# A change to a kernel

A Trainium2 kernel in Tile. Each change is traced through the code before it is run; then its result is given, and at the end why.

## The inputs

From the reference program:

~~~python
D_MODEL = 1024
BATCH = 1
SEQ = 1024
DEPTH = 4
N_MIXERS = 3
EPS = 1e-6
N_A = (DEPTH + 2) // 3
N_B = (DEPTH + 1) // 3
N_C = DEPTH // 3
HG_HEADS = 8
HG_DK = D_MODEL // HG_HEADS
HG_DV = D_MODEL // HG_HEADS
HG_CHUNK = 64
HG_IN = 4 * D_MODEL
SW_HEADS = 16
SW_KV_HEADS = 4
SW_GROUP = SW_HEADS // SW_KV_HEADS
SW_DH = 64
SW_WINDOW = 128
SW_BLOCK = 128
SW_QW = SW_HEADS * SW_DH
SW_KVW = SW_KV_HEADS * SW_DH
SW_IN = 2 * SW_QW + 2 * SW_KVW
ROPE_THETA = 10000.0
POS_OFFSET_MAX = 4096
GD_QK_HEADS = 8
GD_V_HEADS = 16
GD_DK = 128
GD_DV = 128
GD_CONV = 4
GD_CHUNK = 64
GD_QKW = GD_QK_HEADS * GD_DK
GD_VW = GD_V_HEADS * GD_DV
GD_QKV = 2 * GD_QKW + GD_VW
GD_IN = GD_QKV + GD_VW + 2 * GD_V_HEADS
kernel_name = 'hybrid_hgrn2_swa_sink_gdn_interleaved'
~~~

The reference program's inputs, by name, type and shape:

~~~text
x: float32 [1, 1024, 1024]
c: float32 [1, 1024]
positions: int32 [1, 1024]
hgrn_lb: float32 [4, 1024]
ada_w: float32 [4, 1024, 3072]
ada_b: float32 [4, 3072]
norm_g: float32 [4, 1024]
hg_in_w: float32 [2, 1024, 4096]
hg_out_w: float32 [2, 1024, 1024]
hg_onorm: float32 [2, 128]
sw_in_w: float32 [1, 1024, 2560]
sw_out_w: float32 [1, 1024, 1024]
sw_qnorm: float32 [1, 64]
sw_knorm: float32 [1, 64]
sw_sinks: float32 [1, 16]
gd_in_w: float32 [1, 1024, 6176]
gd_out_w: float32 [1, 2048, 1024]
gd_conv_w: float32 [1, 4, 4096]
gd_a_log: float32 [1, 16]
gd_dt_bias: float32 [1, 16]
gd_onorm: float32 [1, 128]
~~~

## The kernel

This version passes the check below. Parts that the changes do not touch are left out, as marked.

~~~python
import math
from contextlib import ExitStack, nullcontext
import numpy as np
import concourse.bass as bass
import concourse.tile as tile
from concourse import mybir
from concourse.masks import make_identity
from concourse._compat import with_exitstack
F32 = mybir.dt.float32
F32R = mybir.dt.float32r
BF16 = mybir.dt.bfloat16
I32 = mybir.dt.int32
# ... lines 13 to 17 left out
P = 128
T = 1024
D = 1024
KT = D // P
HT = 512
NC = HT // P
EPS = 1e-6
RSQRT_MAGIC = float(0x5F3759DF)
RAW, WB = 3, 4
NB = {"n_acc": 1, "n_sq": 2}
GB = {"k": 5, "q": 4, "kt": 4, "v": 4, "tmp": 2, "tb": 4, "of": 2, "f256": 4, "ot": 1}
SB = {"q": 2, "tmp": 4, "qhi": 2, "pth": 2, "sm": 2, "zs": 2, "of": 3}
EO, EW, EV = 60, 150, 300
PRH, PRS, PR = 150, 200, (150, 150)
# ... lines 32 to 34 left out
AO = ((2, True), (0, True), 0, D, (3, True), (1, True))
ZL = ((2, 1), (3, 0)), ((3, 1), (4, 0)), ((4, 1), (5, 0)), ((5, 1), (6, 0)), ((6, 1),), ((7, 0),), ((7, 1),), ()
def drain(g):
    for _ in g:
        pass
def chain(*gs):
    for g in gs:
        yield from g
def take(g, n):
    for _ in range(n):
        c = next(g, None)
        if c is None:
            return
        yield c
def weave(tc, *streams):
    live = [[g, tot, b, e - b, b, pr] for g, tot, b, e, pr in streams]
    while live:
        s = min(live, key=lambda x: x[4])
        if s[5]:
            with tc.high_priority(offset=s[5]):
                c = next(s[0], None)
        else:
            c = next(s[0], None)
        if c is None:
            live.remove(s)
        else:
            s[4] += c * s[3] / s[1]
class Trunk:
    def __init__(self, ctx, tc, ins):
        self.ctx, self.tc, self.nc, self.ins = ctx, tc, tc.nc, ins
        pool = lambda name, bufs=1, **k: ctx.enter_context(tc.tile_pool(name=name, bufs=bufs, **k))
        self.const = pool("const")
        self.big = pool("big")
        self.wp = pool("wp")
        self.adap = pool("adap")
        self.sm = pool("sm")
        self.ps = pool("ps", space=PSUM)
        self.np_, self.pb, self.pw, self.pe = 0, 3, 0, 0
        self.dram = pool("dram", space=bass.MemoryType.DRAM)
        self.xd = self.dram.tile([D, T], F32, name="xd")
        self.od = [self.dram.tile([D * (1 + n), T], F32, name=f"od{n}") for n in range(2)]
        self.pd = self.dram.tile([D, T], F32, name="pd")
        self.zd = self.dram.tile([2 * D, T], F32, name="zd")
        self.hhi, self.hlo = [None, None], [None, None]
# ... lines 79 to 81 left out
    def hslot(self, name):
        return self.big.tile([P, KT, HT], F32R, name=name, tag="h", bufs=4)
    def xslot(self, name, dt=F32):
        return self.big.tile([P, KT, HT], dt, name=name, tag="x", bufs=2)
    def open_x(self, hf):
        self.x[hf] = self.xslot(f"x{hf}")
    def early(self, g, pe=0):
        self.pw, self.pe = EW, pe
        with self.tc.high_priority(offset=EO):
            drain(g)
        self.pw = self.pe = 0
    def open_norm(self):
        self.nst = ExitStack()
        self.np = self.nst.enter_context(self.tc.tile_pool(name="np", bufs=1, reuse_waits="tile", side="right"))
    def spill_x(self, hf):
        sl = slice(hf * HT, (hf + 1) * HT)
        self.nc.sync.dma_start(self.xd.rearrange("(k p) t -> p k t", p=P)[:, :, sl], self.x[hf])
    def fill_x(self, hf):
        sl = slice(hf * HT, (hf + 1) * HT)
        self.open_x(hf)
        self.nc.sync.dma_start(self.x[hf], self.xd.rearrange("(k p) t -> p k t", p=P)[:, :, sl])
    def burst(self):
        return self.tc.high_priority(offset=BURST)
# ... lines 105 to 114 left out
        return self.ps.tile([P, HT], F32, name=name, tag=tag, bufs=bufs)
    def proj_ps(self, name):
        self.np_ = (self.np_ + 1) % self.pb
        return self.psum("ta" if self.np_ == 2 else "proj", name, 1 if self.np_ == 2 else 2)
    def rsqrt(self, x, n, tag, pool=None):
        nc, pool = self.nc, pool or self.sm
        y = pool.tile([P, n], F32, name="rs_y", tag=tag + "y", bufs=2)
        t = pool.tile([P, n], F32, name="rs_t", tag=tag + "t", bufs=2)
        nc.vector.tensor_scalar(y.bitcast(I32), x.bitcast(I32), -0.5, RSQRT_MAGIC, ALU.mult, ALU.add)
        for _ in range(3):
            nc.vector.scalar_tensor_tensor(t, y, -0.5, x, ALU.mult, ALU.mult)
# ... lines 126 to 137 stand in the diff
        with self.tc.high_priority(offset=self.pw):
            nc.sync.dma_start(raw, src)
            if scale is None:
                nc.scalar.copy(hi, raw)
                nc.vector.tensor_tensor(lo, raw, hi.bitcast(F32), ALU.subtract)
            else:
                nc.scalar.activation(hi, raw, AF.Copy, scale=scale)
                nc.vector.scalar_tensor_tensor(lo, raw, scale, hi.bitcast(F32), ALU.mult, ALU.subtract)
            n = self.tc.cur_priority
        self.tc.cur_priority = n + self.pw
        return hi, lo
    def load_cols(self, w, c0, scale=None):
# ... lines 150 to 155 stand in the diff
    def mm3(self, out, a, b, start, stop):
        mm = self.nc.tensor.matmul
        mm(out, a[0], b[0], start=start, stop=False)
        mm(out, a[0], b[1], start=False, stop=False)
        self.mm = mm(out, a[1], b[0], start=False, stop=stop)
    def setup(self, tmp):
        nc, const, ins = self.nc, self.const, self.ins
        self.ident = const.tile([P, P], F32, name="ident")
        make_identity(nc, self.ident)
# ... lines 165 to 167 left out
        rows = tmp.tile([96, P], F32, name="rows")
# ... lines 169 to 173 left out
        brows = tmp.tile([96, P], F32, name="brows")
        nc.sync.dma_start(brows, ins["ada_b"].rearrange("l (k p) -> (l k) p", p=P))
        self.par = const.tile([P, 96], F32, name="par")
        pt = self.psum("tr", "par_ps", 1)
        nc.tensor.transpose(pt[:, :75], rows[:75, :], self.ident[:75, :75])
        nc.tensor.transpose(pt[:, 128:224], brows, self.ident[:96, :96])
# ... lines 180 to 185 left out
        m = tmp.tile([P, 8], F32, name="lb_m")
        e = tmp.tile([P, 4, 8], F32, name="lb_e")
        s = tmp.tile([P, 8], F32, name="lb_s")
# ... lines 189 to 207 left out
    def conv_taps(self, sp):
# ... lines 209 to 211 left out
        pt = self.psum("tr", "taps_ps", 1)
        nc.tensor.transpose(pt[:, :P], rows, self.ident)
# ... lines 214 to 237 left out
    def load_x(self, sp, hf):
# ... lines 239 to 243 left out
        for c in range(NC):
            tt, ts = hf * NC + c, slice(c * P, (c + 1) * P)
            xt = sp.tile([P, D], F32, name="x_in", tag="x_in", bufs=3)
            nc.sync.dma_start(xt, x[tt * P:(tt + 1) * P, :])
            sq = sp.tile([P, D], F32, name="x_sq", tag="x_sq", bufs=1)
            nc.scalar.activation(sq, xt, AF.Square, accum_out=ssq[:, c:c + 1])
            for g in range(2):
                pt = self.proj_ps("x_ps")
                for k in range(4):
                    nc.tensor.transpose(pt[:, k * P:(k + 1) * P], xt[:, (4 * g + k) * P:(4 * g + k + 1) * P], self.ident)
                dst = self.x[hf][:, 4 * g:4 * g + 4, ts]
                src = pt.rearrange("p (k t) -> p k t", k=4)
                (nc.scalar.copy if n % 2 else nc.vector.tensor_copy)(dst, src)
                n += 1
        return ssq
# ... lines 259 to 274 stand in the diff
        pi = sp.tile([8, P], I32, name="pos_i", tag="pos_i", bufs=1)
        pf = sp.tile([8, P], F32, name="pos_f", tag="pos_f", bufs=1)
        nc.sync.dma_start(pi, ins["positions"].rearrange("o (n p) -> (o n) p", p=P))
        nc.vector.tensor_copy(pf, pi)
        pt = self.psum("tr", "pos_ps", 1)
        nc.tensor.transpose(pt[:, :8], pf, self.ident[:8, :8])
        pos = sp.tile([P, 8], F32, name="pos", tag="pos", bufs=1)
# ... lines 282 to 286 left out
        ang = tmp("ang")
        nc.vector.tensor_tensor(ang, pos[:, :, None].to_broadcast([P, 8, 32]), invf[:, None, :].to_broadcast([P, 8, 32]), ALU.mult)
        n_ = tmp("rev")
        big = 12582912.0
# ... lines 291 to 298 left out
        cs = tmp("cs")
# ... lines 300 to 307 left out
        for nm, sc in (("sw_qnorm", 0.125), ("sw_knorm", 1.0)):
# ... lines 309 to 315 left out
            for a in range(2):
                o = slice(a * 32, a * 32 + 32)
# ... lines 318 to 321 left out
            self.rope.append(self.dram.tile([P, 1024], F32, name="rope_" + nm))
            nc.gpsimd.dma_start(self.rope[-1], cs_)
    def ada_first(self, i, sp, steps):
        nc = self.nc
        w = self.ins["ada_w"][i].rearrange("(k p) n -> p k n", p=P)
        for part, pe in steps:
            wk = self.hslot("ada_w0").bitcast(F32)
# ... lines 329 to 331 left out
            if pe:
                pr = self.psum("lev", "ada_row", 2)
                for k in range(KT):
                    nc.tensor.matmul(pr[0:1, :], self.cT[:, k:k + 1], wk[:, k, :], start=k == 0, stop=k == KT - 1)
                acc = acc[0:1, :]
                nc.scalar.copy(acc, pr[0:1, :])
            else:
                for k in range(KT):
# ... lines 340 to 347 left out
    def ada(self, i, parts):
# ... lines 349 to 352 left out
        for part in parts:
            acc = self.adap.tile([P, HT], F32, name="ada_acc", tag="acc", bufs=1)
            for k in range(KT):
                wt = self.wp.tile([P, HT], F32, name="ada_w", tag="raw", bufs=RAW)
# ... lines 357 to 359 left out
            at = self.wp.tile([P, HT], F32, name="ada_t", tag="raw", bufs=RAW)
            nc.vector.transpose(at, acc)
            nc.vector.tensor_reduce(red[:, part - p0, :], at.rearrange("p (j r) -> p j r", r=32), AX.X, ALU.add)
            if part == parts[-1]:
# ... lines 364 to 366 left out
                for m in range(4):
                    ms = slice(m * 32, (m + 1) * 32)
# ... lines 369 to 372 left out
    def ada_cols(self, i, part, acc):
# ... lines 374 to 377 left out
        c0 = part * 4
        nc.vector.tensor_tensor(self.mod[:, i, c0:c0 + 4], pm[:, 0:4], self.adab[:, i * 24 + c0:i * 24 + c0 + 4], ALU.add)
        if part in (2, 3):
            self.scales(i, c0 - 8, 4)
# ... lines 382 to 388 left out
    def norm_stats(self, hf, ssq=None):
        nc = self.nc
        x = self.x[hf]
        tmp = lambda name: self.np.tile([P, HT], F32, name=name, tag=name, bufs=NB[name])
        ms = self.sm.tile([P, NC], F32, name="n_ms", tag="n_ms", bufs=2)
        if ssq is None:
            acc = tmp("n_acc")
            for k in range(KT):
                if k == 0:
                    nc.scalar.activation(acc, x[:, k, :], AF.Square)
                else:
                    sq = tmp("n_sq")
# ... lines 401 to 406 left out
        nc.vector.tensor_scalar(ms, ssq, 1.0 / D, EPS, ALU.mult, ALU.add)
# ... lines 408 to 413 left out
    def norm_apply(self, i, hf, rb):
        nc = self.nc
        x = self.x[hf]
        self.hhi[hf], self.hlo[hf] = self.hslot("hhi"), self.hslot("hlo")
        hhi, hlo = self.hhi[hf], self.hlo[hf]
        for k in range(KT):
            t = self.psum("lev", "n_t", 2)
            G, S = self.gcol[:, i, k:k + 1], self.shift(i, k)
# ... lines 422 to 425 left out
    def proj_fm(self, w, c0, evac, halves=(0, 1)):
        w = self.pre.pop(c0, None) or self.load_cols(w, c0)
        for hf in halves:
            ps = self.proj_ps("proj_ps")
# ... lines 430 to 438 left out
    def rest(self, i, w_out, ks, os, hf, scale=None):
        ws = [[self.load_w(w_out[k * P:(k + 1) * P, a * HT:(a + 1) * HT], scale) for a in range(2)] for k in ks]
# ... lines 441 to 448 left out
    def gdn(self, i, side):
        nc, ins = self.nc, self.ins
        w_in = ins["gd_in_w"][0].rearrange("(k p) n -> p k n", p=P)
        st = ExitStack()
        gp = st.enter_context(self.tc.tile_pool(name="gdn", bufs=1, reuse_waits="tile"))
        U, H, C = 8, 16, 8
        bufs = GB
# ... lines 456 to 460 left out
        raw = self.wp.tile([P, HT], F32, name="w_raw", tag="raw", bufs=RAW)[:, :KT * 32].rearrange("p (k n) -> p k n", k=KT)
# ... lines 462 to 533 left out
        def conv(dd, hf, ps, ct, out):
            xs = gp.tile([P, HT + 3], F32, name="gd_xs", tag="xs", bufs=2)
# ... lines 536 to 550 left out
            with self.tc.issue_after(last.ins):
                drain(take(self.last, self.parts))
# ... lines 553 to 566 left out
        def proj_kq(u, dd, halves=((0, 1),)):
# ... lines 568 to 602 left out
        def proj_v(u, dd):
            for a in range(2):
                def ev(hf, ps):
                    vT = tl("tb")
                    conv(dd, hf, ps, 16 + 2 * u + a, vT)
                    pt = trans(vT, "vtr_ps")
                    v = dd["v"][a, hf] = tl("v")
                    for c in range(NC):
                        cs = slice(c * P, (c + 1) * P)
                        nc.scalar.activation(v[:, cs], pt[:, cs], AF.Copy, scale=dd["ir"][:, hf * NC + c:hf * NC + c + 1])
                yield from self.proj_fm(w_in, 2 * D + (2 * u + a) * P, ev)
        def proj_z(u, dd, halves=(0, 1)):
            for a in range(2):
                def ev(hf, ps):
                    th = tl("tb")
                    nc.scalar.activation(th, ps, AF.Tanh, scale=0.5)
                    nc.vector.scalar_tensor_tensor(th, th, 1.0, ps, ALU.add, ALU.mult)
                    nc.sync.dma_start(place(self.zd, 2 * u + a, hf), th)
                yield from self.proj_fm(w_in, 4 * D + (2 * u + a) * P, ev, halves)
        def inverse(u, dd):
# ... lines 623 to 684 left out
            lo, up = slice(0, 64), slice(64, 128)
# ... lines 686 to 703 left out
            nc.scalar.copy(Z[R[1], :, 0:32], za[R[1]])
# ... lines 705 to 708 left out
            self.apart([lambda g=g, q=q: nc.tensor.matmul(z[q, g % 8, :], uv[lo, g, up], Z[lo, g, :], start=True, stop=True)
                       for n in range(8) for g, q in ((n, up), (n + 8, lo))])
            for b in (0, 1):
                nc.gpsimd.tensor_copy(uv[R[b], :, R[b]], Uc[R[b]])
            nc.scalar.copy(Z[up, 0:8], z[up])
            nc.vector.tensor_copy(Z[up, 8:16], z[lo])
            yield 2200
            z = bank("z_ps", 64)
            self.apart([lambda g=g, q=q: nc.tensor.matmul(z[q, g % 8, :], Z[up, g, :], uv[up, g, up], start=True, stop=True)
                       for n in range(8) for g, q in ((n + 8, up), (n, lo))])
            nc.scalar.copy(uv[lo, 0:8, up], z[lo])
            nc.vector.tensor_copy(uv[lo, 8:16, up], z[up])
# ... lines 721 to 739 left out
        def scan(u, dd):
            S = None
            f256 = lambda name: gp.tile([P, 256], F32, name="gd_" + name, tag="f256", bufs=bufs["f256"])
            hd = [slice(a * P, (a + 1) * P) for a in range(2)]
            for n in range(C):
# ... lines 745 to 748 left out
                cs = slice(c * P, (c + 1) * P)
                po = self.psum("o", "w_ps", 1)
                qse = None
                if S is not None:
# ... lines 753 to 757 left out
                    for a in range(2):
                        h = 2 * u + a
                        nc.vector.scalar_tensor_tensor(y[:, hd[a]], pks[:, hd[a]], col(ned, h, n), dd["v"][a, hf][:, cs], ALU.mult, ALU.add)
                        nc.scalar.activation(qse[:, hd[a]], pks[:, 256 + a * P:256 + (a + 1) * P], AF.Copy, scale=col(ed, h, n))
                wg, ws = f256("wg"), f256("ws")
                for a in range(2):
                    rhs = y[:, hd[a]] if S is not None else dd["v"][a, hf][:, cs]
                    nc.tensor.matmul(po[:, hd[a]], dd["u"][a, hf][:, cs], rhs, start=True, stop=True)
                    nc.scalar.activation(ws[:, hd[a]], po[:, hd[a]], AF.Copy, scale=col(dd["gw"], a, n))
                    yield 220
                if n < C - 1:
                    pS = self.psum("ta", "S_ps", 1)
                    nc.tensor.matmul(pS[:, 0:256], dd["kt"][hf][:, cs], ws, start=True, stop=True)
                    Sn = gp.tile([P, 256], F32, name="gd_S", tag="S", bufs=2)
                    for a in range(2):
                        if S is None:
                            nc.vector.tensor_copy(Sn[:, hd[a]], pS[:, hd[a]])
                        else:
                            nc.vector.scalar_tensor_tensor(Sn[:, hd[a]], S[:, hd[a]], col(edl, 2 * u + a, n), pS[:, hd[a]], ALU.mult, ALU.add)
                    S = Sn
                    yield 430
                for a in range(2):
                    nc.scalar.activation(wg[:, hd[a]], po[:, hd[a]], AF.Copy, scale=col(dd["gm"], a, n))
                    nc.tensor.matmul(po[:, 256 + a * P:256 + (a + 1) * P], dd["qk"][a, hf][:, cs], wg[:, hd[a]], start=True, stop=True)
                    yield 220
                if qse is not None:
# ... lines 784 to 789 left out
                if c == NC - 1:
                    yield from finish(u, dd, hf, ot, ms)
        w_out, od, on = ins["gd_out_w"][0], self.od[1], self.par[:, 74:75]
        ds = [dict() for _ in range(U)]
        self.parts = 4
        self.early(chain(proj_kq(0, ds[0], ((0,),)), proj_z(1, ds[1], (0,)), proj_z(2, ds[2], (0,))), EV)
        drain(self.last)
        self.spill_x(1)
        decays()
        drain(proj_kq(0, ds[0], ((1,),)))
        weave(self.tc, (inverse(0, ds[0]), 34300, 0, 0.85, 100),
              (chain(proj_z(0, ds[0], (1,)), proj_v(0, ds[0]), proj_z(1, ds[1], (1,)), proj_kq(1, ds[1])), 62400, 0, 1, 0))
        self.pb = 2
        for u in range(U):
            cs = [proj_z(x, ds[x], hv) for x, *hv in ZL[u]]
            tot = 10400 * sum(len(z) - 1 for z in ZL[u])
            if u + 2 < U:
                cs.append(proj_kq(u + 2, ds[u + 2]))
                tot += 20800
            if u + 1 < U:
                cs.append(proj_v(u + 1, ds[u + 1]))
                tot += 20800
            st_ = [(scan(u, ds[u]), 18000, 0, 1, PR[0])]
            if u + 1 < U:
                st_.append((inverse(u + 1, ds[u + 1]), 34300, 0, 1, PR[1]))
            else:
                self.fill_x(0)
                cs += [self.out_load(od, 0, KT, 0, gp, "tmp", 2, (self.zd, "tb", bufs["tb"])), self.out_mm(i, w_out, 0, KT, 0, on), self.out_load(od, 0, KT, 1, gp, "tmp", 2, (self.zd, "tb", bufs["tb"]))]
                tot += 41600
            weave(self.tc, *st_, (chain(*cs), tot, 0, 1, 0), (take(side, NS[2]), NS[2], 0, 1, 0))
        drain(side)
        st.close()
        st = ExitStack()
        tp = st.enter_context(self.tc.tile_pool(name="gdo", bufs=1, reuse_waits="tile"))
        self.fill_x(1)
        yield chain(self.out_mm(i, w_out, 0, KT, 1, on), self.out_load(od, KT, KT, 0, tp, "o_in", 3, (self.zd, "o_z", 3)),
                    self.out_mm(i, w_out, KT, KT, 0, on), self.out_load(od, KT, KT, 1, tp, "o_in", 3, (self.zd, "o_z", 3)))
        yield self.out_mm(i, w_out, KT, KT, 1, on)
        st.close()
        self.pb = 3
    def hgrn2(self, i, side):
        j = i // 3
        w_in = self.ins["hg_in_w"][j].rearrange("(k p) n -> p k n", p=P)
        w_out, od, on = self.ins["hg_out_w"][j], self.od[0], self.par[:, 72 + j:73 + j]
        st = ExitStack()
# ... lines 835 to 841 stand in the diff
            def ev_q(hf, ps):
                sg = tl("tmp")
                nc.scalar.activation(sg, ps, AF.Sigmoid)
                d["q", hf] = mp.tile([P, NG, 48], F32, name="hg_q", tag="q", bufs=bufs["q"])
                gr = lambda x: x.rearrange("p (g t) -> p g t", g=NG)
                nc.vector.tensor_tensor(d["q", hf][:, :, :32], gr(ps), gr(sg), ALU.mult)
            def ev_f(hf, ps):
                f, kg, qf, k0 = tl("f"), tl("kg"), tl("qf"), tl("k0")
                nc.scalar.activation(f, ps, AF.Sigmoid)
                nc.scalar.activation(k0, ps, AF.Sigmoid, scale=-1.0)
                if i:
                    om, lb = self.omlb[:, h:h + 1], self.lb[:, h:h + 1]
                    nc.vector.tensor_scalar(f, f, om, lb, ALU.mult, ALU.add)
                    nc.vector.tensor_scalar(k0, k0, om, None, ALU.mult)
                f2, k2, g2 = (x.rearrange("p (n b) -> p n b", b=2) for x in (f, k0, kg))
                nc.scalar.copy(g2[:, :, 1], k2[:, :, 1])
                nc.vector.tensor_tensor(g2[:, :, 0], k2[:, :, 0], f2[:, :, 1], ALU.mult)
                q = d["q", hf]
                qv = q[:, :, :32].rearrange("p g (n b) -> p g n b", b=2)
                fv, wv = (x.rearrange("p (g n b) -> p g n b", g=NG, b=2) for x in (f, qf))
                nc.vector.tensor_tensor(q[:, :, 32:], qv[:, :, :, 1], fv[:, :, :, 1], ALU.mult)
                nc.vector.tensor_tensor(wv[:, :, :, 0], qv[:, :, :, 0], fv[:, :, :, 0], ALU.mult)
                nc.vector.tensor_tensor(wv[:, :, :, 1], q[:, :, 32:], fv[:, :, :, 0], ALU.mult)
                d["f", hf], d["kg", hf], d["qf", hf], d["k0", hf] = f, kg, qf, k0
            def ev_z(hf, ps):
                sg = tl("tmp")
                nc.scalar.activation(sg, ps, AF.Sigmoid)
                d["zs", hf] = tl("zs")
                nc.vector.tensor_tensor(d["zs", hf], ps, sg, ALU.mult)
            for p in parts:
                yield from self.proj_fm(w_in, "qfvz".index(p) * D + h * P, {"q": ev_q, "f": ev_f, "z": ev_z}[p], halves)
# ... lines 873 to 887 stand in the diff
            h, hf, z = pend.pop()
            rows = (slice(h * P, (h + 1) * P), slice(hf * HT, (hf + 1) * HT))
            t = tl("tmp")
            nc.sync.dma_start(t, self.pd[rows])
            nc.vector.tensor_tensor(v4(z, "c b"), v4(t, "b c"), v4(z, "c b"), ALU.mult)
            nc.sync.dma_start(od[rows], z)
# ... lines 894 to 900 stand in the diff
                def products(*xks):
                    pl = self.psum("lev", "lev_ps", 2)[:, :192 * len(xks)].rearrange("p (n t) -> p n t", t=192)
                    def mm(n, c, g):
                        (x, k), gs = xks[n], slice(g * 32, (g + 1) * 32)
                        return nc.tensor.matmul(pl[gs, n, c * 48:(c + 1) * 48], k[:, c * P + g * 32:c * P + (g + 1) * 32], x[:, 4 * c + g, :], start=True, stop=True)
                    self.tied([lambda n=n, c=c, g=g: mm(n, c, g) for n in range(len(xks)) for c in range(NC) for g in range(4)])
                    return pl
                fv = f.rearrange("p (n b) -> p n b", b=2)
                F = mp.tile([P, HT // 2], F32, name="hg_F", tag="hg_F", bufs=2)
                nc.vector.tensor_tensor(F, fv[:, :, 0], fv[:, :, 1], ALU.mult)
                for l in (1, 3, 5):
                    j = 1 << l
                    nq = HT // (4 * j)
                    qv, kv = (x.rearrange("p (n b j) -> p n b j", b=4, j=j) for x in (qf, kg))
# ... lines 915 to 917 left out
                    X = mp.tile([P, NC * 7 * 32], F32, name="hg_X", tag="hg_X", bufs=bufs["X"])[:, :nq * nx * j]
                    xv = X.rearrange("p (n b j) -> p n b j", b=nx, j=j)
                    nc.scalar.copy(xv[:, :, 0:3, :], qv[:, :, 1:4, :])
                    nc.vector.tensor_tensor(xv[:, :, 3:5, :], qv[:, :, 2:4, :], bc(1, 3, 2), ALU.mult)
                    nc.vector.tensor_tensor(xv[:, :, nx - 1, :], xv[:, :, 4, :], bc(1, 2, 1)[:, :, 0, :], ALU.mult)
                    if j < 32:
                        xg = X.rearrange("p (g t) -> p g t", g=NG)
                        pl = products((xg, kg), (q, k0)) if l == 1 else products((xg, kg))
# ... lines 926 to 935 left out
                    else:
                        for g in range(4):
                            gs = slice(g * 32, (g + 1) * 32)
                            nc.gpsimd.tensor_copy(at[gs, :, gs], A[gs].rearrange("p (c t) -> p c t", c=NC))
                        pl = self.psum("lev", "lev_ps", 2).rearrange("p (c b t) -> p c b t", c=NC, t=32)
                        def mm(c, k, g, x, b):
                            return nc.tensor.matmul(pl[g * 32:(g + 1) * 32, c, b], kg[:, c * P + k * 32:c * P + (k + 1) * 32], xv[:, c, x, :], start=True, stop=True)
                        self.tied([lambda c=c, m=m: mm(c, *m) for c in range(NC) for m in (
                            (0, 3, slice(6, 7), slice(3, 4)), (0, 0, slice(0, 4, 3), slice(1, 3)),
                            (1, 1, slice(1, 5, 3), slice(2, 4)), (2, 2, slice(2, 3), slice(3, 4)))])
                        for k, g, b0, b1 in ((0, 0, 1, 3), (1, 1, 2, 4), (2, 2, 3, 4), (0, 3, 3, 4)):
                            nc.scalar.copy(at[k * 32:(k + 1) * 32, :, b0 * 32:b1 * 32], pl[g * 32:(g + 1) * 32, :, b0:b1, :].rearrange("p c b t -> p c (b t)"))
# ... lines 948 to 955 left out
                    Fn = mp.tile([P, nq], F32, name="hg_F", tag=f"hg_F{l}", bufs=2)
# ... lines 957 to 960 left out
                for c in range(NC):
                    cs = slice(c * P, (c + 1) * P)
                    nc.tensor.transpose(pt[:, cs], kg[:, cs], self.ident)
                yield 436
                kht = tl("kht")
                nc.scalar.copy(kht, pt)
                po = self.psum("o", "o_ps", 1)
                ssq = mp.tile([P, NC], F32, name="hg_ssq", tag="hg_ssq", bufs=2)
                on = tl("tmp")
                for c in range(NC):
                    cs = slice(c * P, (c + 1) * P)
                    if S is not None:
                        nc.tensor.matmul(po[:, cs], qf[:, cs], S, start=True, stop=False)
                    nc.tensor.matmul(po[:, cs], at[:, c, :], v[:, c, :], start=S is None, stop=True)
                    yield 436
# ... lines 976 to 982 stand in the diff
                            nc.vector.scalar_tensor_tensor(Sn, S, F[:, c:c + 1], pS[:, :P], ALU.mult, ALU.add)
                        S = Sn
                        yield 218
                    nc.scalar.activation(on[:, cs], po[:, cs], AF.Square, accum_out=ssq[:, c:c + 1])
                ms = mp.tile([P, NC], F32, name="hg_ms", tag="hg_ms", bufs=2)
                nc.vector.tensor_scalar(ms, ssq, 1.0 / P, EPS, ALU.mult, ALU.add)
                r = self.rsqrt(ms, NC, "hg", mp)
                if h < HA:
                    nc.vector.tensor_tensor(v4(on, "b c"), v4(po, "c b"), r[:, :, None, None].to_broadcast([P, NC, 4, 32]), ALU.mult)
                    ob = tl("tmp")
# ... lines 993 to 996 left out
                    pend.append((h, hf, d["zs", hf]))
                else:
                    nc.vector.tensor_tensor(on.rearrange("p (c t) -> p c t", c=NC), po.rearrange("p (c t) -> p c t", c=NC), r[:, :, None].to_broadcast([P, NC, P]), ALU.mult)
                    pt = self.psum("tr", "ot_ps", 1)
                    for c in range(NC):
                        cs = slice(c * P, (c + 1) * P)
                        nc.tensor.transpose(pt[:, cs], on[:, cs], self.ident)
                    yield 436
                    of = tl("tmp")
                    nc.vector.tensor_tensor(of, pt, d["zs", hf], ALU.mult)
                    ohi, olo = tl("f", F32R), tl("f", F32R)
                    nc.scalar.copy(ohi, of)
                    nc.vector.tensor_tensor(olo, of, ohi.bitcast(F32), ALU.subtract)
                    d["o", hf] = (ohi, olo)
                d["S"] = S
                yield 1
# ... lines 1013 to 1028 stand in the diff
                a = chain(self.out_load(od, 0, HA, 0, mp, "tmp", bufs["tmp"]), a, self.out_load(od, 0, HA, 1, mp, "tmp", bufs["tmp"]))
            weave(self.tc, (mix(H - 1, ds[H - 1], (hf,)), 9250, 0, SPH, PRH), (a, HA * 5200, 0, 1, 0))
            yield self.rest(i, w_out, range(HA, H), [ds[h]["o", hf] for h in range(HA, H)], hf, on)
        st.close()
    def proj_tm(self, ws, evac, tps=range(4)):
        for tp in tps:
            ps = self.proj_ps("projt_ps")
            for t2 in range(2):
                tt = 2 * tp + t2
                hf, ts = tt // 4, slice((tt % 4) * P, (tt % 4 + 1) * P)
                for k in range(KT):
                    w = ws[k // 2]
                    self.mm3(ps[:, t2 * 256:(t2 + 1) * 256], (self.hhi[hf][:, k, ts], self.hlo[hf][:, k, ts]),
                             (w[0][:, k % 2, :], w[1][:, k % 2, :]), k == 0, k == KT - 1)
# ... lines 1043 to 1048 stand in the diff
        hi, lo = self.oo[k0, hf] = self.hslot("o_hi"), self.hslot("o_lo")
        for k in range(nk):
            t = pool.tile([P, HT], F32, name="o_in", tag=tag, bufs=nb)
            nc.sync.dma_start(t, od[(k0 + k) * P:(k0 + k + 1) * P, sl])
            if gates:
                zd, ztag, znb = gates
                z = pool.tile([P, HT], F32, name="o_z", tag=ztag, bufs=znb)
                nc.sync.dma_start(z, zd[(k0 + k) * P:(k0 + k + 1) * P, sl])
# ... lines 1057 to 1059 left out
            nc.scalar.copy(hi[:, k, :], t)
            nc.vector.tensor_tensor(lo[:, k, :], t, hi[:, k, :].bitcast(F32), ALU.subtract)
            yield 1
    def out_mm(self, i, w_out, k0, nk, hf, scale=None):
        hi, lo = self.oo[k0, hf]
        wo = w_out.rearrange("(k p) n -> p k n", p=P)[:, k0:k0 + nk, :]
        for j in range(KT):
            ps = self.proj_ps("outp_ps")
            w = self.load_cols(wo, j * P, scale)
            for k in range(nk):
                a = [x[:, k % 4, :] for x in w[k // 4]]
                self.mm3(ps, a, (hi[:, k, :], lo[:, k, :]), k == 0, k == nk - 1)
# ... lines 1072 to 1074 left out
    def swa(self, i, side):
        nc, ins = self.nc, self.ins
        w_in = ins["sw_in_w"][0].rearrange("(k p) n -> p k n", p=P)
        st = ExitStack()
        sp = st.enter_context(self.tc.tile_pool(name="swa", bufs=1, reuse_waits="tile"))
        G = 4
        bufs = SB
# ... lines 1082 to 1084 left out
        for t, src in zip(tabs, self.rope):
            nc.sync.dma_start(t, src)
# ... lines 1087 to 1090 left out
        nc.vector.tensor_copy(identb, self.ident)
# ... lines 1092 to 1096 left out
        k012 = self.xslot("kst", F32R).rearrange("p (g h) t -> p g (h t)", h=2)
# ... lines 1098 to 1103 left out
        def rotate(tp, ps, cg, sg, out=None):
            p4 = ps.rearrange("p (t h d) -> p t h d", t=2, h=4)
            a, b = tl("tmp"), tl("tmp")
            a4, b4 = (x.rearrange("p (t h d) -> p t h d", t=2, h=4) for x in (a, b))
            bc = lambda tb, s: tb[:, 2 * tp:2 * tp + 2, None, s].to_broadcast([P, 2, 4, s.stop - s.start])
            nc.vector.tensor_tensor(a4, p4, bc(cg, slice(0, 64)), ALU.mult)
            nc.vector.tensor_tensor(b4[:, :, :, 0:32], p4[:, :, :, 32:64], bc(sg, slice(0, 32)), ALU.mult)
            nc.vector.tensor_tensor(b4[:, :, :, 32:64], p4[:, :, :, 0:32], bc(sg, slice(32, 64)), ALU.mult)
            out = a if out is None else out
            nc.vector.tensor_tensor(out, a, b, ALU.add)
            return out
        def sumsq(ps, out):
            sq = tl("tmp")
            nc.scalar.activation(sq, ps, AF.Square)
            nc.vector.tensor_reduce(out, sq.rearrange("p (a d) -> p a d", d=64), AX.X, ALU.add)
        ks = {}
        def ev_k(tp, ps):
            if tp % 2 == 0:
                ks["ms"] = sp.tile([P, 16], F32, name="k_ms", tag="k_ms", bufs=1)
            sumsq(ps, ks["ms"][:, (tp % 2) * 8:(tp % 2) * 8 + 8])
            ks[tp % 2] = rotate(tp, ps, cgk, sgk)
            if tp % 2 == 0:
# ... lines 1126 to 1128 left out
            for n in range(2):
                kr = ks[n].rearrange("p (a d) -> p a d", d=64)
                nc.vector.tensor_tensor(kr, kr, r[:, n * 8:n * 8 + 8, None].to_broadcast([P, 8, 64]), ALU.mult)
                for t2 in range(2):
                    pt = self.psum("tr", "kt_ps", 1)
                    for h in range(4):
                        nc.tensor.transpose(pt[:64, h * P:(h + 1) * P], kr[:, t2 * 4 + h, :], self.ident)
                    t0 = 2 * (tp - 1 + n) + t2
                    ts = slice(t0 * P, (t0 + 1) * P)
                    p4 = pt.rearrange("p (h t) -> p h t", h=4)
                    for dst, src in ((k012[:, :3, ts], p4[:64, :3]), (k3[:, ts], p4[:64, 3])):
                        nc.scalar.copy(dst[:64], src)
                        nc.vector.tensor_tensor(dst[64:], src, dst[:64].bitcast(F32), ALU.subtract)
        def ev_v(tp, ps):
            v2 = slice(2 * tp, 2 * tp + 2)
            p3 = ps.rearrange("p (t n) -> p t n", t=2)
            nc.scalar.copy(v[:, v2, :], p3)
        def proj_q(g, d, tps=range(4)):
            def ev_q(tp, ps):
                hf = tp // 2
                if tp % 2 == 0:
                    d["q"][hf] = tl("q", n=4 * 256)
                    d["ms"] = sp.tile([P, 16], F32, name="q_ms", tag="q_ms", bufs=2)
                sumsq(ps, d["ms"][:, (tp % 2) * 8:(tp % 2) * 8 + 8])
                rotate(tp, ps, cgq, sgq, d["q"][hf][:, (tp % 2) * HT:(tp % 2 + 1) * HT])
                if tp % 2 == 1:
                    nc.vector.tensor_scalar(d["ms"], d["ms"], 1.0 / 64, EPS, ALU.mult, ALU.add)
                    d["rq"][hf] = self.rsqrt(d["ms"], 16, "q", sp)
            yield from self.proj_tm(self.load_tm(w_in, g * 256), ev_q, tps)
        def proj_z(g, d):
            for m in range(2):
                def ev_z(hf, ps):
                    th = tl("tmp")
                    nc.scalar.activation(th, ps, AF.Tanh, scale=0.5)
                    if m == 0:
                        d["zs"][hf] = tl("zs", n=2 * HT).rearrange("p (m t) -> p m t", m=2)
                    nc.vector.scalar_tensor_tensor(d["zs"][hf][:, m, :], th, 1.0, ps, ALU.add, ALU.mult)
                c0 = 1536 + g * 256 + m * P
                yield from self.proj_fm(w_in, c0, ev_z)
        def mix(g, d, halves=(0, 1)):
            vg = v[:, :, g * 64:(g + 1) * 64]
            sk = sink[:, 4 * g:4 * g + 4]
            for n in range(4 * halves[0], 4 * halves[-1] + 4):
                hf, nn = n // 4, n % 4
                k0 = P if n == 0 else 0
                kb = slice((n - 1) * P + k0, (n + 1) * P)
                nk = 256 - k0
                pt = self.psum("tr", "qt_ps", 1)
                for h in range(4):
                    o = nn * 256 + h * 64
                    nc.tensor.transpose(pt[:64, h * P:(h + 1) * P], d["q"][hf][:, o:o + 64], self.ident)
                yield 436
                qhi, qlo = tl("qhi", F32R), qls[n % 2]
                nc.scalar.copy(qhi[:64], pt[:64])
                nc.scalar.copy(qhi[64:], pt[:64])
# ... lines 1184 to 1188 left out
                for hp in range(2):
                    ps = self.psum("lev", "s_ps", 2).rearrange("p (h k) -> p h k", h=2)
                    pss.append(ps)
                    for h2 in range(2):
                        hs = slice((2 * hp + h2) * P, (2 * hp + h2 + 1) * P)
                        nc.tensor.matmul(ps[:, h2, :nk], identb, band[:, k0:256], start=True, stop=False)
# ... lines 1195 to 1197 left out
                    nc.vector.tensor_reduce(m[:, 2 * hp:2 * hp + 2], ps[:, :, :nk], AX.X, ALU.max)
# ... lines 1199 to 1204 left out
                for h in range(4):
                    nc.scalar.activation(sm[:, h, :nk], pss[h // 2][:, h % 2, :nk], AF.Exp, bias=nm[:, h:h + 1], scale=rq[:, h:h + 1], accum_out=den[:, h:h + 1])
# ... lines 1207 to 1213 left out
                for b in range(nkb):
                    pt = self.psum("s", "pt_ps", 1)
                    for h in range(4):
                        nc.tensor.transpose(pt[:, h * P:(h + 1) * P], sm[:, h, b * P:(b + 1) * P], self.ident)
                    yield 436
                    ph = tl("pth")
                    nc.scalar.copy(ph, pt)
                    p4s.append(ph.rearrange("p (m a t) -> p m a t", m=2, a=2))
# ... lines 1222 to 1224 left out
                cs = slice(nn * P, (nn + 1) * P)
                if nn == 0:
                    of = tl("of", n=2 * HT).rearrange("p (m t) -> p m t", m=2)
                nc.vector.tensor_tensor(of[:, :, cs], po, d["zs"][hf][:, :, cs], ALU.mult)
                if nn == 3 and g == G - 1:
                    ohi, olo = tl("of", F32R, 2 * HT), tl("of", F32R, 2 * HT)
                    flat = of.rearrange("p m t -> p (m t)")
                    nc.scalar.copy(ohi, flat)
# ... lines 1233 to 1238 left out
        def proj_v(hf):
            return self.proj_tm(self.load_tm(w_in, 1280), ev_v, (2 * hf, 2 * hf + 1))
        ds = [dict(q=[None, None], zs=[None, None], rq=[None, None]) for _ in range(G)]
        drain(self.last)
        self.early(chain(proj_v(0), proj_q(0, ds[0], (0, 1))))
        self.spill_x(1)
        drain(proj_v(1))
        drain(self.proj_tm(self.load_tm(w_in, 1024), ev_k))
        drain(chain(proj_z(0, ds[0]), proj_q(0, ds[0], (2, 3))))
        w_out, od = ins["sw_out_w"][0], self.od[0]
        for g in range(G - 1):
            weave(self.tc, (mix(g, ds[g]), 28000, 0, 1, PRS), (chain(proj_q(g + 1, ds[g + 1]), proj_z(g + 1, ds[g + 1])), 42000, 0, 1, 0), (take(side, NS[1]), NS[1], 0, 1, 0))
        drain(side)
        KA = 2 * (G - 1)
        for hf in range(2):
            self.fill_x(hf)
        for hf in range(2):
            a = self.out_mm(i, w_out, 0, KA, hf)
            if hf == 0:
                a = chain(self.out_load(od, 0, KA, 0, sp, "tmp", SB["tmp"]), a, self.out_load(od, 0, KA, 1, sp, "tmp", SB["tmp"]))
            weave(self.tc, (mix(G - 1, ds[G - 1], (hf,)), 14000, 0, SPS, PRS), (a, KA * 5200, 0, 1, 0))
            yield self.rest(i, w_out, range(KA, KT), ds[G - 1]["o", hf], hf)
        st.close()
@with_exitstack
def trunk(ctx: ExitStack, tc: tile.TileContext, x, c, positions, hgrn_lb, ada_w, ada_b, norm_g,
          hg_in_w, hg_out_w, hg_onorm, sw_in_w, sw_out_w, sw_qnorm, sw_knorm, sw_sinks,
          gd_in_w, gd_out_w, gd_conv_w, gd_a_log, gd_dt_bias, gd_onorm, out, layers=(0, 1, 2, 3)):
# ... lines 1266 to 1271 left out
    with tc.tile_pool(name="start", bufs=1, reuse_waits="tile") as sp:
        k.setup(sp)
        rb = k.norm_stats(0, k.load_x(sp, 0))
        k.rope_tables(sp)
        for x in AO:
            if isinstance(x, tuple):
                k.ada_first(layers[0], sp, [x])
            elif layers[0] == 0:
                k.preload(hg_in_w[0], (x,))
# ... lines 1281 to 1288 stand in the diff
    for n, i in enumerate(layers):
        nxt = layers[n + 1] if n + 1 < len(layers) else None
        side = iter(())
        if n == 0:
            side = k.ada(i, (4, 5))
        if nxt is not None:
            side = chain(side, k.ada(nxt, (0, 1, 2)), k.ada(nxt, (3, 4, 5)))
        body = (k.hgrn2, k.swa, k.gdn)[i % 3](i, side)
        for hf, t in enumerate(body):
            drain(t)
            if nxt is None:
                k.store_x(out, hf)
            else:
                if hf == 0:
                    k.open_norm()
# ... lines 1304 to 1311 stand in the diff
_INS = ["x", "c", "positions", "hgrn_lb", "ada_w", "ada_b", "norm_g", "hg_in_w", "hg_out_w", "hg_onorm", "sw_in_w",
        "sw_out_w", "sw_qnorm", "sw_knorm", "sw_sinks", "gd_in_w", "gd_out_w", "gd_conv_w", "gd_a_log", "gd_dt_bias",
        "gd_onorm"]
_OUTS = [((1, 1024, 1024), "float32")]
def kernel(**inputs):
    import numpy as _np
    import concourse.bacc as _bacc
    import concourse.tile as _tile
    from concourse import mybir as _mybir
    from concourse.bass_utils import run_bass_kernel_spmd as _run
    nc = _bacc.Bacc("TRN2", target_bir_lowering=False, num_devices=1)
    arrays, args = {}, []
    for name in _INS:
        a = _np.ascontiguousarray(inputs[name])
        arrays[f"in_{name}_dram"] = a
        args.append(nc.dram_tensor(f"in_{name}_dram", a.shape, _mybir.dt.from_np(a.dtype), kind="ExternalInput").ap())
    for n, (shape, dtype) in enumerate(_OUTS):
        dt = _mybir.dt.from_np(_np.dtype(dtype))
        args.append(nc.dram_tensor(f"out_{n}_dram", shape, dt, kind="ExternalOutput").ap())
# ... lines 1331 to 1334 left out
~~~

## The check

Each version is built for the chip and then run in the instruction-level simulator with its race detector on. The run must end, and the outputs must be finite and agree with the reference within bounds. A version can fail by a data race, a semaphore race, a deadlock, NaN or inf, wrong values, a read of memory that it has not written, or a refusal by the build. The simulator fills memory that was never written with NaN and refuses most reads of bytes that still belong to an earlier tile. Tile gives a tile its slot at its first write; tiles of one tag take their slots in the order in which the code first writes them, while other ready work may be reordered; a deadlock over slots is found when the kernel is built. The race detector takes semaphore waits and drains, with what follows from them, as order. Queue order serves between TensorE's matmuls and transposes, except in the row-tile case below; on another engine it does not order a compute instruction's write after an earlier compute instruction's read, whatever the distance. It also counts as data races, when nothing orders them, two engines on one PSUM bank and 32-partition quadrant, reads included; two matmuls from different row tiles of one tiling mode into one bank and quadrant; and two Pool instructions in which different Q7 cores both read or both write the same 16 partitions, the cores being counted from each operand's start partition. A wait on an engine's compute instruction covers its earlier compute instructions. Most reads of SBUF or PSUM bytes last written under another tensor's name are refused, padding included.

## Change 1, to the kernel above

~~~diff
--- before.py
+++ after.py
@@ -126,12 +126,12 @@
             nc.vector.tensor_tensor(t, t, y, ALU.mult)
             nc.vector.scalar_tensor_tensor(y, t, 1.5, y, ALU.add, ALU.mult)
         return y
-    def load_w(self, src, scale=None):
-        nc = self.nc
+    def load_w(self, src, scale=None, pool=None):
+        nc, pool = self.nc, pool or self.wp
         shape = list(src.shape)
         raw = self.wp.tile([P, HT], F32, name="w_raw", tag="raw", bufs=RAW)
-        hi = self.wp.tile([P, HT], F32R, name="w_hi", tag="whi", bufs=WB)
-        lo = self.wp.tile([P, HT], F32R, name="w_lo", tag="wlo", bufs=WB)
+        hi = pool.tile([P, HT], F32R, name="w_hi", tag="whi", bufs=WB)
+        lo = pool.tile([P, HT], F32R, name="w_lo", tag="wlo", bufs=WB)
         raw, hi, lo = (x[:, :math.prod(shape[1:])] for x in (raw, hi, lo))
         if len(shape) == 3:
             raw, hi, lo = (x.rearrange("p (a b) -> p a b", a=shape[1]) for x in (raw, hi, lo))
@@ -150,6 +150,8 @@
         return [self.load_w(w[:, a:min(a + 4, w.shape[1]), c0:c0 + P], scale) for a in range(0, w.shape[1], 4)]
     def load_tm(self, w, c0):
         return [self.load_w(w[:, 2 * a:2 * a + 2, c0:c0 + 256]) for a in range(4)]
+    def load_wide(self, w, c0, pool):
+        return [self.load_w(w[:, k, c0:c0 + HT], None, (None, pool)[k % 2]) for k in range(KT)]
     def preload(self, w, cols):
         w = w.rearrange("(k p) n -> p k n", p=P)
         self.pre.update((c0, self.load_cols(w, c0)) for c0 in cols)
@@ -259,16 +261,16 @@
     def store_x(self, out, hf):
         nc = self.nc
         o = out.rearrange("o t d -> (o t) d")
-        with self.tc.tile_pool(name=f"out{hf}", bufs=1, reuse_waits="tile", side="right") as op:
-            for g in range(2):
-                for c in range(NC):
-                    t0 = (hf * NC + c) * P
-                    xo = op.tile([P, HT], F32, name="x_out", tag="x_out", bufs=5)
-                    pt = self.proj_ps("xo_ps")
-                    for k in range(4):
-                        nc.tensor.transpose(pt[:, k * P:(k + 1) * P], self.x[hf][:, 4 * g + k, c * P:(c + 1) * P], self.ident)
-                    (nc.scalar.copy if c % 2 else nc.vector.tensor_copy)(xo, pt)
-                    nc.sync.dma_start(o[t0:t0 + P, g * HT:(g + 1) * HT], xo)
+        for g in range(2):
+            xs = self.hslot("x_out").bitcast(F32)
+            for c in range(NC):
+                t0 = (hf * NC + c) * P
+                xo = xs[:, c, :]
+                pt = self.proj_ps("xo_ps")
+                for k in range(4):
+                    nc.tensor.transpose(pt[:, k * P:(k + 1) * P], self.x[hf][:, 4 * g + k, c * P:(c + 1) * P], self.ident)
+                (nc.scalar.copy if c % 2 else nc.vector.tensor_copy)(xo, pt)
+                nc.sync.dma_start(o[t0:t0 + P, g * HT:(g + 1) * HT], xo)
     def rope_tables(self, sp):
         nc, ins = self.nc, self.ins
         tmp = lambda name: sp.tile([P, 8, 32], F32, name="rope_" + name)
@@ -835,7 +837,7 @@
         mp = st.enter_context(self.tc.tile_pool(name=f"hg{i}", bufs=1, reuse_waits="tile"))
         nc = self.nc
         H, HA, NG = 8, 7, 4 * NC
-        bufs = {"X": 1, "q": 3, "f": 3, "kg": 3, "qf": 3, "tmp": 3, "v": 3, "zs": 4, "kht": 1, "k0": 2}
+        bufs = {"X": 1, "q": 3, "f": 2, "kg": 3, "qf": 3, "tmp": 3, "zs": 4, "kht": 1, "k0": 2}
         def tl(tag, dt=F32):
             return mp.tile([P, HT], dt, name=f"hg_{tag}", tag=tag, bufs=bufs[tag])
         def proj(h, d, parts, halves=(0, 1)):
@@ -873,15 +875,18 @@
         ats = [mp.tile([P, NC, P], F32, name=f"hg_at{n}") for n in range(2)]
         for t in ats:
             nc.gpsimd.memset(t, 0.0)
-        def proj_v(m, halves=(0, 1)):
-            ws = self.load_tm(w_in, 2 * D + 2 * m * P)
-            for hf in halves:
-                v = mp.tile([P, NC, 256], F32, name="hg_v", tag="v", bufs=bufs["v"])
-                def ev(tp, ps):
-                    nc.scalar.copy(v[:, 2 * (tp % 2):2 * (tp % 2) + 2, :], ps.rearrange("p (c n) -> p c n", c=2))
-                yield from self.proj_tm(ws, ev, (2 * hf, 2 * hf + 1))
-                for h in (2 * m, 2 * m + 1):
-                    ds[h]["v", hf] = v[:, :, (h % 2) * P:(h % 2 + 1) * P]
+        vs, v7 = [None, None], [mp.tile([P, NC, P], F32, name=f"hg_v7{n}") for n in range(2)]
+        def proj_v(m):
+            def ev(tt, ps):
+                hf, c = divmod(tt, NC)
+                if vs[hf] is None:
+                    vs[hf] = self.xslot("hg_v").rearrange("p (c a) n -> p c (a n)", a=2)
+                n = HT - m * P
+                nc.scalar.copy(vs[hf][:, c, m * HT:m * HT + n], ps[:, :n])
+                if m:
+                    nc.scalar.copy(v7[hf][:, c, :], ps[:, n:])
+            yield from self.proj_wide(self.load_wide(w_in, 2 * D + m * HT, mp), ev, range(2 * NC))
+        value = lambda h, hf: v7[hf] if h == H - 1 else vs[hf][:, :, h * P:(h + 1) * P]
         v4 = lambda x, o: x.rearrange(f"p ({o} r) -> p c b r", c=NC, b=4)
         pend = []
         def gate():
@@ -894,7 +899,8 @@
         def mix(h, d, halves=(0, 1)):
             S = d.get("S")
             for hf in halves:
-                q, f, kg, qf, v = (d[x, hf] for x in ("q", "f", "kg", "qf", "v"))
+                q, f, kg, qf = (d[x, hf] for x in ("q", "f", "kg", "qf"))
+                v = value(h, hf)
                 k0 = d["k0", hf]
                 at = ats[hf]
                 A = mp.tile([P, P], F32, name="hg_A", tag="hg_A", bufs=2)
@@ -976,7 +982,7 @@
                     if not (hf == 1 and c == NC - 1):
                         pS = self.psum("s", "s_ps", 1)
                         nc.tensor.matmul(pS[:, :P], kht[:, cs], v[:, c, :], start=True, stop=True)
-                        Sn = mp.tile([P, P], F32, name="hg_S", tag="hg_S", bufs=3)
+                        Sn = mp.tile([P, P], F32, name="hg_S", tag="hg_S", bufs=2)
                         if S is None:
                             nc.vector.tensor_copy(Sn, pS[:, :P])
                         else:
@@ -1013,16 +1019,21 @@
         ds = [dict() for _ in range(H)]
         drain(self.last)
         gv = proj_v(0)
-        self.early(chain(proj(0, ds[0], "qf", (0,)), take(gv, 8)))
+        self.early(chain(proj(0, ds[0], "qf", (0,)), take(gv, 16)))
+        self.spill_x(1)
         drain(chain(gv, proj(0, ds[0], "qf", (1,))))
         for h in range(H - 1):
             ns = 18 if h == 0 else NS[0]
-            if h % 2 == 0:
-                g = chain(proj(h, ds[h], "z"), proj(h + 1, ds[h + 1], "qfz"))
-            else:
-                g = chain(proj(h + 1, ds[h + 1], "qf"), proj_v((h + 1) // 2))
-            weave(self.tc, (mix(h, ds[h]), 16000, 0, 1, PRH), (g, 41600, 0, 1, 0), (take(side, ns), ns, 0, 1, 0))
+            gs = {0: [(0, "z")], 1: [], H - 2: [(h, "z"), (h + 1, "qfz")]}.get(h, [(h, "z")])
+            if h < H - 2:
+                gs.append((h + 1, "qfz" if h == 0 else "qf"))
+            g, tot = chain(*[proj(x, ds[x], p) for x, p in gs]), 10400 * sum(len(p) for _, p in gs)
+            if h == 1:
+                g, tot = chain(g, proj_v(1)), tot + 41600
+            weave(self.tc, (mix(h, ds[h]), 16000, 0, 1, PRH), (g, tot, 0, 1, 0), (take(side, ns), ns, 0, 1, 0))
         drain(side)
+        for hf in range(2):
+            self.fill_x(hf)
         for hf in range(2):
             a = self.out_mm(i, w_out, 0, HA, hf, on)
             if hf == 0:
@@ -1043,6 +1054,15 @@
                     if k % 4 == 3:
                         yield 1300
             evac(tp, ps)
+    def proj_wide(self, ws, evac, tts):
+        for tt in tts:
+            ps = self.proj_ps("projw_ps")
+            hf, ts = tt // 4, slice((tt % 4) * P, (tt % 4 + 1) * P)
+            for k in range(KT):
+                self.mm3(ps, (self.hhi[hf][:, k, ts], self.hlo[hf][:, k, ts]), ws[k], k == 0, k == KT - 1)
+                if k % 2:
+                    yield 1300
+            evac(tt, ps)
     def out_load(self, od, k0, nk, hf, pool, tag, nb, gates=None):
         nc = self.nc
         sl = slice(hf * HT, (hf + 1) * HT)
@@ -1281,8 +1301,7 @@
         drain(k.norm_apply(layers[0], 0, rb))
         k.last = k.norm_apply(layers[0], 1, k.norm_stats(1, k.load_x(sp, 1)))
         drain(k.last)
-        if layers[0] % 3:
-            k.spill_x(0)
+        k.spill_x(0)
         k.conv_taps(sp)
     k.level_masks()
     k.nst.close()
@@ -1304,8 +1323,7 @@
                 a = k.norm_apply(nxt, hf, k.norm_stats(hf))
                 if hf == 0:
                     drain(a)
-                    if nxt % 3:
-                        k.spill_x(0)
+                    k.spill_x(0)
                 else:
                     k.last = a
                     k.nst.close()
~~~

### Trace

1. The hunks, in order.
 - `load_w` gains `pool`: whi/wlo (WB=4 each) can come from `mp`; `raw` stays in `wp`.
 - `load_wide` is new: 8 loads of [128,512], alternating `wp` and `mp`.
 - `store_x` drops its right-side pool (5 × 2 KiB) and stages in an `h` slot, viewed as F32.
 - hgrn2 bufs: `f` 3→2, tag `v` gone.
 - `proj_v` is rewritten: head values live in two `x` slots (`vs`), and head 7's live in `v7` tiles.
 - `mix` takes `v` from `value(h, hf)`.
 - `hg_S` 3→2.
 - The hgrn2 schedule changes: `spill_x(1)`, new part lists, `fill_x` for both halves.
 - `proj_wide` is new: one bank per token tile.
 - `spill_x(0)` becomes unconditional in both places.

2. `load_w`/`load_wide`. `w[:, k, c0:c0+HT]` is [128,512], so `raw[:, :512]` is the whole tile and the 3-D rearrange is skipped. k=0,2,4,6 fill the four `wp` slots; k=1,3,5,7 fill the four `mp` slots. All eight pairs are live at once, exactly 4 per tag. Could a fifth `wp` load come before the last matmul of `proj_wide`? In the prologue, `chain(gv, proj(0, ds[0], "qf", (1,)))` exhausts `gv` before the next `load_cols`. At h=1, `chain(g, proj_v(1))` puts it last, `mix` loads no weights, and the printed part of `ada` uses only tag `raw` of `wp`. Each `raw` is released once hi and lo are made. The load tags close.

3. `proj_wide`. For tt=0: hf 0, ts 0:128, and 8 `mm3` calls, 24 matmuls, into ps [128,512] F32, one 2 KiB bank; start at k=0, stop at k=7. tt=3 has ts 384:512; tt=7 has hf 1. It yields at k=1,3,5,7: 4 × 1300 × 8 = 41600, matching `tot + 41600`. Operands are F32R, written by the ACT copy and the DVE subtract. Legal.

4. `ev` indices. `vs` is [128,8,512] seen as [128,4,1024].
 - m=0: n=512, columns 0:512 (heads 0–3).
 - m=1: n=384, columns 512:896 (heads 4–6); `ps[:, 384:512]`, head 7, goes to `v7`.
 - `value` reads h*128:(h+1)*128 for h≤6, so up to 896; columns 896:1024 are neither written nor read.
 Heads 4–7 are written in the h=1 weave, which runs to exhaustion before `mix(4)`. Each read has a writer under its own name.

5. Does `vs` take an `x` slot whose residual is still wanted? `take(gv, 16)` covers the 16 yields of tt=0..3, but tt=3's `evac` follows its last yield, so only tt=0,1,2 are evacuated; these write `vs[0]`. `x[0]` was spilled beforehand: `k.spill_x(0)` now runs in the start block and after each `drain(a)`. `vs[1]` is first written at tt=4, after `self.spill_x(1)`. `drain(self.last)` precedes both, so `norm_apply(…, 1)` has read `x[1]` already. Tile holds each `vs` first write until that slot's readers, the spill DMA included, are done. Both halves survive in `xd`.

6. Refill. `fill_x(0)` and `fill_x(1)` come after the weaves for h=0..6; the last reads of `vs` are in `mix(6)`. `mix(7)` reads only `v7`. `rest` and `out_mm` then find `self.x[hf]` filled. The next spill into `xd` follows these reads, and Tile tracks `xd`. The residual path closes.

7. Part lists.
 - h=0: z0, then q1, f1, z1 (41600).
 - h=1: q2, f2, then `proj_v(1)` (20800+41600).
 - h=2..5: z of h, then q, f of h+1 (31200).
 - h=6: z6, q7, f7, z7 (41600).
 Is `d["zs", hf]` set before `mix` uses it? At h=2, z half 0 is done at 5200/31200=0.17 and half 1 at 0.33, against mix half ends near 0.33 and 0.66. At h=0 they come at 0.125 and 0.25; at h=1 they are already there. `zs` has four slots, and at h=6 heads 6 and 7 use four; earlier ones go as `gate` finishes, independently of the new z.

8. `f` with two slots, between heads. At h=1, `f[2,1]` is emitted near 20800/62400=0.33, before the second half of `mix(1)` reads `f[1,1]`. Is that a cycle? The printed read is `nc.vector.tensor_tensor(F, fv[:, :, 0], fv[:, :, 1], ALU.mult)`; it needs `f[1,1]` and an `hg_F` slot (2), nothing of head 2. It is ready early and carries offset PRH. `k0[2,1]` likewise waits for head 1's l=1 products, which do not depend on head 2's projection; blocked projection banks are proj/ta, while mix uses lev, s, o, tr. No cycle.

9. `f` at head 7 is the sharpest place. The tag order is f[7,0], f[7,1], ohi0, olo0, ohi1, olo1 over two slots. ohi0 takes f[7,0]'s slot. olo0 needs f[7,1]'s, freed by the F product of `mix(7, …, (1,))`, emitted after `rest(0)` and, in layer 0, after the next layer's norm. Does that product need olo0? It needs f[7,1], written at h=6, and an `hg_F` slot; mix(7,0) holds at most one. It writes no `f` tile, so tag order does not bind it. Being ready, it can be scheduled ahead of the blocked subtract, since scheduling happens at the context's exit. `of` keeps one `tmp` slot meanwhile, which that product does not use. ohi1/olo1 follow `rest(0)`'s reads, emitted earlier. Unprinted lines of `mix` might read `f` again; nothing printed does. It delays but does not lock.

10. `hg_S` with two: Sn for chunk c+1 reuses the slot of the S read in chunk c by the matmul and by the `scalar_tensor_tensor` that made its successor. Both precede it. Closed.

11. `store_x`. The `h` order in layer 3 ends o_hi0, o_lo0, o_hi1, o_lo1, x_out ×4. The first x_outs wait on `out_mm(0)`, all emitted earlier; the later ones on DMAs out or `out_mm(1)`. `xs[:, c, :]`, c=0..3, is written fully before its DMA. PSUM is read by ACT or DVE only. Closed.

12. Space.
 - Growth of `mp`: +16 (whi/wlo) +4 (v7) −12 (v) −2 (f) −0.5 (S) = +5.5 KiB.
 - Old layer 3 held `mp` plus a 10 KiB out pool; the new layer 0 peak is `mp` plus `np` (1+2 tiles, 6 KiB): net 1.5 KiB over a sum known to fit.
 - New printed total: big 96, wp 22, acc 2, mp about 77, np 6, so about 203 KiB of roughly 208 by the Trainium skill's SBUF page, leaving about 4.8 KiB for const, sm and small tiles. The printed ones of const (ident 512 B, par 384 B) are small; much of the rest is left out, so the exact total cannot be formed.

13. Forecast. Nothing printed gives a race, stale read or wrong index. The riskiest new access is olo0's first write into a two-slot `f` tag; the independent F product of head 7's second half closes it. The remaining doubts are that slot wait and the SBUF margin; a pass is expected.

Verdict before the run: it passes the check (chance of passing: 73 in 100).

### Result

The version passed the check. It also gave the right result on a Trainium2 chip.

## Why change 1 passed

A near version deadlocked:

~~~text
DeadlockException: Deadlock detected!
Tile x0_5671 (needed by I-5672, InstDMACopy from kernel.py::102) is waiting for a slot of tag 'x' of pool 'big' (bufs=2); all of that tag's slots are held by hg_v_739, hg_v_845.
Tile w_hi_1820 (needed by I-1823, InstTensorCopy from kernel.py::141) is waiting for a slot of tag 'whi' of pool 'wp' (bufs=4); all of that tag's slots are held by w_hi_1727, w_hi_1739, w_hi_1751, w_hi_1763.
Tile s_ps_2083 (needed by I-2084, InstMatmult from kernel.py::984) is waiting for a slot of tag 's' of pool 'ps' (bufs=1); all of that tag's slots are held by s_ps_2064.
[cut]
~~~

From that version to this one:

~~~diff
--- before.py
+++ after.py
@@ -886,5 +886,5 @@
                 if m:
                     nc.scalar.copy(v7[hf][:, c, :], ps[:, n:])
-            return self.proj_wide(self.load_wide(w_in, 2 * D + m * HT, mp), ev, range(2 * NC))
+            yield from self.proj_wide(self.load_wide(w_in, 2 * D + m * HT, mp), ev, range(2 * NC))
         value = lambda h, hf: v7[hf] if h == H - 1 else vs[hf][:, :, h * P:(h + 1) * P]
         v4 = lambda x, o: x.rearrange(f"p ({o} r) -> p c b r", c=NC, b=4)
~~~

The change could most easily have broken on slots of `whi`. `load_wide` makes eight weight pairs, four of them in `wp`, where `WB` is 4, so while they are alive no other `load_cols` tile gets a slot. At h == 1 `chain(g, proj_v(1))` places it behind `proj(2, …, "qf")`, whose loads need that tag too.

What keeps this safe is `yield from self.proj_wide(self.load_wide(w_in, 2 * D + m * HT, mp), ev, range(2 * NC))`: it makes `proj_v` a generator, so the loads run when the chain reaches it, after head 2's projections.

The near version wrote `return`, so `load_wide` ran at the call, before the weave. Its message shows it: `w_hi_1820` waits while `w_hi_1727, w_hi_1739, w_hi_1751, w_hi_1763` hold all four slots, most likely the wide load's `wp` tiles. Their last readers are the matmuls of `proj_wide`, whose banks of the `proj_ps` tags are first written after head 2's, which need `w_hi_1820`: likely the cycle. The `x0_5671` and `s_ps_2083` waits are likely consequences.

The deciding rule comes from the code (a generator body runs at its first `next`) and from Tile's rule that one tag's tiles are first written in code order; no skill page decides it.

The trace in hindsight. Step 2 decided it: it asked whether "a fifth `wp` load" could "come before the last matmul of `proj_wide`" and closed by chain order. It never quoted `yield from`, which makes the loads follow that order, so the reason is only partly given. The recounts hold: 4 × 1300 × 8 = 41600; columns 512:896 for heads 4 to 6; growth 16 + 4 − 12 − 2 − 0.5 = 5.5 KiB; about 203 KiB in step 12. Steps 9 and 12 rested partly on left-out lines; the result settles both: the two-slot `f` tag does not lock and the pools fit.

To carry over. When a helper that loads weights into a full tag is placed later in a chain, check that its loads run when the chain reaches it and not at the call: `return` of a generator with loads as arguments runs them early.
